# A change to a kernel

A Trainium2 kernel in Tile for eight cores. Each change is traced through the code before it is run; then its result is given, and at the end why.

## The inputs

From the reference program:

~~~python
D_MODEL = 1024
BATCH = 1
SEQ = 512
DEPTH = 2
N_BRANCH = 4
BRANCH_W = 256
SGU_GROUPS = 4
SGU_GD = BRANCH_W // SGU_GROUPS
SGU_CHUNK = 128
ATT_HEADS = 4
ATT_HD = 64
IDX_HEADS = 8
IDX_HD = 64
TOPK_MAX = 256
QBLOCK = 128
ROPE_THETA = 10000.0
MLSTM_HEADS = 4
MLSTM_HD = 64
MLSTM_CHUNK = 128
CONV_WIDTH = 3
D_FF = 4 * D_MODEL
EPS = 1e-6
SPLIT_SIZES = (
    BRANCH_W, BRANCH_W,
    ATT_HEADS * ATT_HD, ATT_HEADS * ATT_HD, ATT_HEADS * ATT_HD,
    IDX_HEADS * IDX_HD, IDX_HD, IDX_HEADS,
    MLSTM_HEADS * MLSTM_HD, MLSTM_HEADS * MLSTM_HD, MLSTM_HEADS * MLSTM_HD, MLSTM_HEADS * MLSTM_HD,
    MLSTM_HEADS, MLSTM_HEADS,
    BRANCH_W, BRANCH_W, BRANCH_W,
    N_BRANCH * D_MODEL,
)
IN_W = sum(SPLIT_SIZES)
kernel_name = "hybrid_gated_parallel_mixers"
_drawn_inputs = setup_float32
def setup_float32(seed: int = 0) -> dict:
    key = jax.random.key(0)
    ks = jax.random.split(key, 20)
    f32 = jnp.float32
    def nrm(k, shape, scale):
        return jax.random.normal(k, shape, f32) * scale
    def gain(k, shape):
        return 1.0 + 0.02 * jax.random.normal(k, shape, f32)
    f_bias = jnp.linspace(3.0, 6.0, MLSTM_HEADS, dtype=f32)[None, :] + 0.1 * jax.random.normal(ks[11], (DEPTH, MLSTM_HEADS), f32)
    return {
        "x": nrm(ks[0], (BATCH, SEQ, D_MODEL), 1.0),
        "ln_mix": gain(ks[1], (DEPTH, D_MODEL)),
        "w_in": nrm(ks[2], (DEPTH, D_MODEL, IN_W), D_MODEL ** -0.5),
        "sgu_norm": gain(ks[3], (DEPTH, BRANCH_W)),
        "sgu_w": nrm(ks[4], (DEPTH, SGU_GROUPS, SGU_CHUNK, SGU_CHUNK), SGU_CHUNK ** -0.5),
        "sgu_b": gain(ks[5], (DEPTH, SGU_GROUPS, SGU_CHUNK)),
        "q_norm": gain(ks[6], (DEPTH, ATT_HD)),
        "k_norm": gain(ks[7], (DEPTH, ATT_HD)),
        "kidx_norm": gain(ks[8], (DEPTH, IDX_HD)),
        "mlstm_i_bias": nrm(ks[10], (DEPTH, MLSTM_HEADS), 0.1),
        "mlstm_f_bias": f_bias,
        "mlstm_norm": gain(ks[12], (DEPTH, MLSTM_HEADS * MLSTM_HD)),
        "conv_w": nrm(ks[13], (DEPTH, CONV_WIDTH, BRANCH_W), CONV_WIDTH ** -0.5),
        "w_branch": nrm(ks[14], (DEPTH, N_BRANCH, BRANCH_W, D_MODEL), BRANCH_W ** -0.5),
        "w_out": nrm(ks[15], (DEPTH, D_MODEL, D_MODEL), D_MODEL ** -0.5),
        "ln_mlp": gain(ks[16], (DEPTH, D_MODEL)),
        "w_up": nrm(ks[17], (DEPTH, D_MODEL, D_FF), D_MODEL ** -0.5),
        "w_down": nrm(ks[18], (DEPTH, D_FF, D_MODEL), D_FF ** -0.5),
    }
def setup_float32(seed=0):
    import zlib
    import numpy as np
    out = dict(_drawn_inputs(seed))
    spreads = {}
    factors = {'sgu_norm': 8.0,
     'sgu_b': 6.31,
     'q_norm': 8.0,
     'k_norm': 8.0,
     'kidx_norm': 6.444,
     'mlstm_i_bias': 8.0,
     'mlstm_norm': 7.934}
    for name, (base, spread) in spreads.items():
        noise = np.random.default_rng([zlib.crc32(name.encode()), seed]).standard_normal(out[name].shape)
        drawn = base * np.exp(spread * noise) if base else spread * noise
        out[name] = __import__('jax').numpy.asarray(drawn.astype(out[name].dtype))
    for name, factor in factors.items():
        out[name] = (out[name] * factor).astype(out[name].dtype)
    return out
def setup_inputs():
    return {k: jnp.asarray(v).astype(jnp.bfloat16) for k, v in setup_float32(0).items()}
~~~

## The kernel

This version passes the check below. Parts that the changes do not touch are left out, as marked.

~~~python
import numpy as np
import concourse.bass as bass
from concourse import mybir
NC8 = 8
F16 = mybir.dt.float16
BF = mybir.dt.bfloat16
F32 = mybir.dt.float32
I16 = mybir.dt.int16
ACT = mybir.ActivationFunctionType
ALU = mybir.AluOpType
AX = mybir.AxisListType
ALL8 = ("core_a", "core_b", "hbm")
# ... lines 13 to 16 left out
NBR = 3664
CW = NBR // 8
# ... lines 19 to 32 left out
def _tables():
# ... lines 34 to 44 left out
    bias = np.zeros((8, 128, 256 + 256 + 128 + 256), np.float32)
    for c in range(8):
# ... lines 47 to 61 left out
        for tt in range(4):
# ... lines 63 to 86 left out
        bias[c, 0:64, 256:512] = np.tile(mb, (1, 4))
# ... lines 88 to 92 left out
def kernel(tc, ins, outs):
    nc = tc.nc
    V, S, G, PE = nc.vector, nc.scalar, nc.gpsimd, nc.tensor
# ... lines 96 to 100 left out
    with contextlib.ExitStack() as st:
        cp = st.enter_context(tc.sbuf_pool(name="const", bufs=1))
        wp = st.enter_context(tc.sbuf_pool(name="wts", bufs=2))
        bp = st.enter_context(tc.sbuf_pool(name="big", bufs=1))
        sp = st.enter_context(tc.sbuf_pool(name="work", bufs=1))
        pb = st.enter_context(tc.psum_pool(name="pbig", bufs=4))
        ps = st.enter_context(tc.psum_pool(name="psml", bufs=4))
        def pbig(shape=(128, 512), dt=F32, name="pbt"):
            return pb.tile(list(shape), dt, name=name, tag="pb")
        def psml(shape, dt=F32, name="pst"):
            return ps.tile(list(shape), dt, name=name, tag="ps")
        pid = nc.sync.partition_id()
        pidv = nc.vector.partition_id()
# ... lines 114 to 120 left out
        id32, ones32 = c32[:, 0:128], c32[:, 128:256]
        jneg, jflag, seg = c32[:, 256:264], c32[:, 264:272], c32[:, 272:304]
        cosT, sinT = c32[:, 306:370], c32[:, 370:434]
        id16, fold16, swap16 = c16[:, 0:128], c16[:, 128:256], c16[:, 256:384]
# ... lines 125 to 136 left out
        ones128 = cp.tile([128, 128], F16, name="ones128")
        V.memset(ones128[:], 1.0)
        ones128 = ones128[:]
# ... lines 140 to 142 left out
        LW = []
        def alloc_w():
# ... lines 145 to 154 left out
            w["gx"] = wp.tile([128, 2], BF, name="gx")
            w["gk"] = wp.tile([128, 1], BF, name="gk")
# ... lines 157 to 160 left out
            w["ifb"] = wp.tile([4, 2], BF, name="ifb")
# ... lines 162 to 168 left out
        def load_small(l, part=0, after=None):
            w = LW[l]
            q = nc.scalar if part == 1 else nc.sync
            if part != 2:
                dep(q.dma_start(out=w["gx"][:, 0:1], in_=ins["ln_mix"][l].rearrange("(p o) -> p o", o=1)), after)
                kx = ins["kidx_norm"][l].rearrange("(p o) -> p o", o=1)
                dep(q.dma_start(out=w["gk"][0:64], in_=kx), after)
                dep(q.dma_start(out=w["gk"][64:96], in_=kx[32:64]), after)
                dep(q.dma_start(out=w["gk"][96:128], in_=kx[0:32]), after)
# ... lines 178 to 180 left out
            dep(q.dma_start(out=w["ifb"][:, 0:1], in_=ins["mlstm_i_bias"][l].rearrange("(p o) -> p o", o=1)), after)
            dep(q.dma_start(out=w["ifb"][:, 1:2], in_=ins["mlstm_f_bias"][l].rearrange("(p o) -> p o", o=1)), after)
            dep(q.dma_start(out=w["gx"][:, 1:2], in_=ins["ln_mlp"][l].rearrange("(p o) -> p o", o=1)), after)
            dep(q.dma_start(out=w["qkg"][:, 0, :], in_=ins["q_norm"][l:l + 1, :].broadcast_to([64, 64])), after)
            dep(q.dma_start(out=w["qkg"][:, 1, :], in_=ins["k_norm"][l:l + 1, :].broadcast_to([64, 64])), after)
            dep(q.dma_start(out=w["sg"][:], in_=ins["sgu_norm"][l:l + 1, :].broadcast_to([64, 256])), after)
            dep(q.dma_start(out=w["mn"][:], in_=ins["mlstm_norm"][l:l + 1, :].broadcast_to([64, 256])), after)
# ... lines 188 to 191 left out
        def load_big(l, names, after=None):
            w = LW[l]
            q = nc.sync
            for n in names:
                if n == "w1":
                    dep(q.dma_start(out=w["w1"][:], in_=ins["w_in"][l, :, bass.ds(pid * CW, CW)].rearrange("(k p) c -> p k c", p=128)), after)
# ... lines 198 to 201 left out
                elif n == "wg":
                    for i in range(4):
                        dep(q.dma_start(out=w["wg"][:, :, i, :], in_=ins["w_in"][l, :, bass.ds(pid * 128 + (NBR + 1024 * i), 128)].rearrange("(k p) c -> p k c", p=128)), after)
# ... lines 205 to 212 left out
        LW.append(alloc_w())
        LW.append(alloc_w())
        load_small(0, 1)
        load_big(0, ["wk"])
        nc.sync.dma_start(out=c16[:], in_=d16[bass.ds(pid, 1)].rearrange("o p f -> (o p) f"))
        nc.sync.dma_start(out=c32[:], in_=d32[bass.ds(pid, 1)].rearrange("o p f -> (o p) f"))
        load_small(0, 2)
        class Block:
# ... lines 221 to 225 left out
                sem = self.cc.sems[self.i]
                self.i += 1
                inc = self.cc.remote_dma_broadcast_einops(dst, src, remote_sem=sem, **kw)
                self.cc.wait_inc(sem, inc, acquire=[dst])
                return self.cc.last_trigger
# ... lines 231 to 236 stand in the diff
            wm = wp.tile([128, 8], F32, name="wm", bufs=1)
            wkv = w["wk"][:, :, 0:64]
            V.tensor_reduce(out=wm[:], in_=wkv, axis=AX.X, op=ALU.add)
            V.tensor_scalar(out=wm[:], in0=wm[:], scalar1=1.0 / 64, scalar2=None, op0=ALU.mult)
            wmb = wm[:].unsqueeze(2).broadcast_to([128, 8, 64])
            V.tensor_tensor(out=wki[:, :, 0:64], in0=wkv, in1=wmb, op=ALU.subtract)
            G.tensor_copy(out=wki[:, :, 64:96], in_=wki[:, :, 32:64])
            G.tensor_copy(out=wki[:, :, 96:128], in_=wki[:, :, 0:32])
            w["wki"] = wki
            wsm = wp.tile([128, 8, 16], BF, name="wsm")
# ... lines 247 to 264 stand in the diff
            sq = wp.tile([64, 2, 64], F16, name="sq")
            bc = lambda a: a.unsqueeze(1).broadcast_to([64, 2, a.shape[1]])
            G.tensor_tensor(out=cq[:], in0=w["qkg"][:], in1=bc(cosd), op=ALU.mult)
            for h in range(2):
                G.tensor_tensor(out=sq[:, :, 32 * h:32 * h + 32], in0=w["qkg"][:, :, 32 - 32 * h:64 - 32 * h],
                                in1=bc(sind[:, 32 * h:32 * h + 32]), op=ALU.mult)
            w["cqg"], w["sqg"] = cq, sq
            sm = wp.tile([64, 4, 128], F16, name="sm", bufs=1)
            V.scalar_tensor_tensor(out=sm[:], in0=w["sw"][:], scalar=0.5, in1=sgmask.unsqueeze(1).broadcast_to([64, 4, 128]),
                                   op0=ALU.mult, op1=ALU.mult)
            pT = psml([64, 4, 2, 64], F16)
            for g in range(4):
                for h in range(2):
                    PE.transpose(pT[:, g, h, :], sm[:, g, 64 * h:64 * h + 64], id16[0:64, 0:64])
            wT = wp.tile([64, 2, 4, 64], F16, name="wT", bufs=1)
            wtm = wp.tile([64, 4, 64], F16, name="wtm", bufs=1)
            V.tensor_scalar(out=wT[:, 0], in0=pT[:, :, 0, :], scalar1=c32[0:64, 304:305], scalar2=None, op0=ALU.mult)
            V.tensor_scalar(out=wtm[:], in0=pT[:, :, 0, :], scalar1=c32[0:64, 305:306], scalar2=None, op0=ALU.mult)
            V.tensor_tensor(out=wT[:, 1], in0=pT[:, :, 1, :], in1=wtm[:], op=ALU.add)
            w["wT"] = wT
            sb = wp.tile([1, 4, 64], BF, name="sb")
            V.tensor_scalar(out=sb[:], in0=w["sbb"][:], scalar1=0.5, scalar2=None, op0=ALU.mult)
            w["sb"] = sb
            mn = wp.tile([64, 256], F32, name="mnh", bufs=1)
            G.tensor_scalar(out=mn[:], in0=w["mn"][:], scalar1=0.5, scalar2=0.0, op0=ALU.mult, op1=ALU.add)
            w["mnh"] = mn
            cw32 = wp.tile([128, 2, 3], F32, name="cw32")
            G.tensor_copy(out=cw32[:], in_=w["cw"][:])
            cwd = wp.tile([128, 2, 3, 128], F16, name="cwd", bufs=1)
            for a_ in range(2):
                for k_ in range(3):
                    S.activation(out=cwd[:, a_, k_, :], in_=id16, func=ACT.Copy, scale=cw32[:, a_, k_:k_ + 1])
            w["cwd"] = cwd
        def perm(ap, tt):
            return ap[:, 128 * tt:128 * tt + 128]
        def warm(n):
            pj = psml([128, 512])
            for _ in range(n):
                PE.matmul(pj[:], lhsT=idbf, rhs=cbf[:, 0:512], start=True, stop=True)
        def new_x():
            X = [bp.tile([128, 8, 256], F16, name="Xh%d" % h) for h in range(2)]
            sta = [sp.tile([128, 8, 2], F32, name="sta%d" % h, bufs=2) for h in range(2)]
            return X, sta
        def xdst(X, sta):
            return [X[0][:], X[1][:], sta[0][:], sta[1][:]]
        def new_h(dt, name, **kw):
            return [bp.tile([128, 256], dt, name=name + str(h), **kw) for h in range(2)]
        def send_x(blk, h, X, xg):
            blk.send(X[h][:], xg[h][:], **AG)
        def send_stats(blk, sta, xcur):
            for h in range(2):
                xq = sp.tile([128, 256], BF, name="xq", bufs=2)
                S.activation(out=xq[:], in_=xcur[h][:], func=ACT.Square)
                pst = psml([128, 2])
                for tt in range(2):
                    PE.matmul(pst[:, tt:tt + 1], lhsT=perm(xq[:], tt), rhs=onesbf[:], start=True, stop=True)
# ... lines 321 to 324 left out
        def stats(sta):
            ss = sp.tile([128, 2], F32, name="ss", bufs=2)
            V.tensor_reduce(out=ss[:], in_=sta[:].rearrange("p r t -> p t r"), axis=AX.X, op=ALU.add)
            ms = sp.tile([128, 2], F32, name="ms", bufs=2)
            V.tensor_scalar(out=ms[:], in0=ss[:], scalar1=1.0 / 1024, scalar2=EPS, op0=ALU.mult, op1=ALU.add)
            rs = rsqrt(ms[:], [128, 2], "rs", bufs=2)
            return ms, rs
        def to16(a, shape, name):
            r = sp.tile(shape, F16, name=name, bufs=2)
# ... lines 334 to 340 stand in the diff
        def rowmm(pr, dg, n=2):
            for tt in range(n):
                PE.matmul(perm(pr, tt), lhsT=ones128, rhs=dg[:, tt, :], start=True, stop=True)
        def rsqrt(ms, shape, name, bufs=1, dt=F32):
            r = sp.tile(shape, dt, name=name, bufs=bufs)
            G.tensor_tensor(out=r[:], in0=ms, in1=mhalf[0:shape[0], 0:shape[1]], op=ALU.pow)
            return r
        act0 = cp.tile([128, 1], F32, name="act0")
        S.activation(out=act0[:], in_=mhalf[:, 0:1], func=ACT.Exp)
        px = psml([128, 4, 128], BF)
# ... lines 351 to 353 left out
        V.tensor_copy(out=gx0[:], in_=LW[0]["gx"][:, 0:1])
        xg = new_h(F16, "xg")
        xs = new_h(F32, "xs")
# ... lines 357 to 360 left out
        G.tensor_copy(out=oh[:], in_=id32[0:4, 0:4].unsqueeze(2).broadcast_to([4, 4, 64]))
        M1i = bp.tile([128, 150], I16, name="M1")
        M1 = M1i[:].bitcast(F16)
        R1i = bp.tile([128, 9, 150], I16, name="R1")
        R1 = R1i[:].bitcast(F16)
        R2 = bp.tile([64, 9, 256], F16, name="R2")
        G.memset(R1i[:, 0, :], 0)
        G.memset(R2[:, 0, :], 0.0)
        v1 = bp.tile([64, 4, 65], F16, name="v1")
        G.memset(v1[:], 1.0)
        qbd = bp.tile([128, 2, 2, 64], F16, name="qbd")
        aqbd = bp.tile([128, 2, 2, 64], F16, name="aqbd")
        iqbd = bp.tile([128, 4, 2, 64], F16, name="iqbd")
        cbd = bp.tile([128, 2, 2, 65], F16, name="cbd")
        G.memset(qbd[:], 0.0)
        G.memset(aqbd[:], 0.0)
        G.memset(iqbd[:], 0.0)
        G.memset(cbd[:], 0.0)
        ET = mybir.EngineType
        st.enter_context(tc.manual_schedule(engines={ET.PE, ET.DVE, ET.Activation, ET.Pool}))
        for l in range(2):
            w = LW[l]
            if l == 0:
                X, sta = new_x()
                bx = Block(xdst(X, sta))
                for h in range(2):
                    send_x(bx, h, X, xg)
# ... lines 388 to 393 stand in the diff
            Qr = Q[:].rearrange("p (r f) -> p r f", r=8)
            Vr = bp.tile([128, 4, 256], F16, name="Vr")
            kTa = bp.tile([128, 8, 128], F16, name="kTa")
            YA = bp.tile([128, 8, 384], F16, name="YA", tag="g8", bufs=2)
            YBA = bp.tile([128, 8, 128], F16, name="YBA")
            ba = Block([Qr, Vr[:], R1i[:, 1:9, :], kTa[:], R2[:, 1:9, :], YA[:], YBA[:]])
            pki = [pbig([128, 256]), pbig([128, 256])]
# ... lines 401 to 481 stand in the diff
                if k0 == 0:
                    pps[tt] = pbig()
# ... lines 484 to 509 stand in the diff
                    S.activation(out=rl[:], in_=pi[:], func=ACT.Relu, scale=rsq[:, 0:1])
# ... lines 511 to 531 stand in the diff
                    PE.matmul(psc2[64 * s:64 * s + 64], lhsT=wsel[:, j, :], rhs=rls[j][:, 256 * s:256 * s + 256], start=(j == 0), stop=(j == 3))
# ... lines 533 to 543 stand in the diff
            def gate(i):
                pg = pbig()
                pgs[i] = pg
                for k in range(8):
# ... lines 548 to 555 stand in the diff
                    cur = sc if r == 0 else scw
                    V.max(out=m8[:, 8 * r:8 * r + 8], in_=cur[:])
                    yield
                    if r < 15:
                        V.match_replace(out=scw[:], in_to_replace=m8[:, 8 * r:8 * r + 8], in_values=cur[:], imm_value=REPL)
                        yield
            tk = topk_steps()
            def T(n=1):
# ... lines 564 to 570 stand in the diff
            bb = sp.tile([4, 64], F32, name="bb")
            V.tensor_tensor_scan(out=bb[:], data0=ones32[0:4, 0:64], data1=lf[:], initial=0.0, op0=ALU.mult, op1=ALU.add)
            T()
            gl = sp.tile([4, 64], F32, name="gl")
            V.tensor_tensor(out=gl[:], in0=ir[:], in1=bb[:], op=ALU.subtract)
            T()
            cm = sp.tile([4, 64], F32, name="cm")
            V.tensor_tensor_scan(out=cm[:], data0=ones32[0:4, 0:64], data1=gl[:], initial=-1e38, op0=ALU.mult, op1=ALU.max)
            T()
            nmc = sp.tile([4, 1], F32, name="nmc")
# ... lines 581 to 597 stand in the diff
            trig = ba.send(Qr, Psend[:], rearrange="R (S j) t f -> S (t j) R f")
            load_big(l, ["wb", "wo"], trig)
            ba.send(Vr[:], Q[:, O_BV:O_BV + 256], repeat="R (t j) c -> S (R j) t c", sizes=dict(t=4, j=16))
            if l == 0:
                prep2(0)
            S.copy(out=v1[:, :, 0:64], in_=Q[:, O_CV:O_CV + 256].rearrange("p (h d) -> p h d", h=4))
            qk2 = sp.tile([64, 512], F32, name="qk2", tag="t2k", bufs=3)
            S.activation(out=qk2[:], in_=Q[:, O_BQ:O_BQ + 512], func=ACT.Square)
            kw = sp.tile([64, 4, 64], F16, name="kw")
            V.tensor_tensor(out=kw[:], in0=Q[:, O_CK:O_CK + 256].rearrange("p (h d) -> p h d", h=4),
                            in1=wkt[:].unsqueeze(2).broadcast_to([64, 4, 64]), op=ALU.mult)
            pdT = psml([128, 6, 64], F16)
            for j in range(6):
                PE.transpose(pdT[:, j, :], Q[:, O_DB + 128 * j:O_DB + 128 * j + 128], id16[0:64, 0:64])
            pst = psml([128, 2, 2, 65])
# ... lines 613 to 616 left out
            ra = sp.tile([64, 2, 4, 64], F16, name="ra", tag="ra")
            rb = sp.tile([64, 2, 4, 64], F16, name="rb", tag="rb")
            V.tensor_tensor(out=ra[:], in0=qks, in1=w["cqg"][:].unsqueeze(2).broadcast_to([64, 2, 4, 64]), op=ALU.mult)
            dT = sp.tile([128, 6, 64], F16, name="dT")
            S.copy(out=dT[:], in_=pdT[:])
            M1s = M1[:, 0:130].rearrange("p (a e) -> p a e", a=2)
            S.copy(out=M1s[0:64], in_=pst[0:64, :, 0, :])
            S.copy(out=M1s[64:128], in_=pst[64:128, :, 1, :])
            for h in range(2):
                V.tensor_tensor(out=rb[:, :, :, 32 * h:32 * h + 32], in0=qks[:, :, :, 32 - 32 * h:64 - 32 * h],
                                in1=w["sqg"][:, :, 32 * h:32 * h + 32].unsqueeze(2).broadcast_to([64, 2, 4, 32]), op=ALU.mult)
            nst = sp.tile([64, 8], F32, name="nst")
            V.tensor_reduce(out=nst[:], in_=qk2[:].rearrange("p (h d) -> p h d", h=8), axis=AX.X, op=ALU.add)
            T()
            nms = sp.tile([64, 8], F32, name="nms")
            V.tensor_scalar(out=nms[:], in0=nst[:], scalar1=1.0 / 64, scalar2=EPS, op0=ALU.mult, op1=ALU.add)
            nrs = rsqrt(nms[:], [64, 8], "nrs", dt=F16)
            zT = sp.tile([128, 2, 66], F16, name="zT")
            V.tensor_tensor(out=zT[:, :, 2:66], in0=dT[:, 2:4], in1=dT[:, 4:6], op=ALU.mult)
            T()
            V.tensor_copy(out=M1[:, 146:150].rearrange("p (a e) -> p a e", a=2), in_=zT[:, :, 64:66])
            V.tensor_tensor(out=ra[:], in0=ra[:], in1=rb[:], op=ALU.add)
            trig = ba.send(R1i[:, 1:9, :], M1i[:], **AG)
            pcq = psml([128, 4, 64], F16)
            for j in range(2):
                PE.transpose(pcq[:, j, :], Q[:, O_CQ + 128 * j:O_CQ + 128 * j + 128], id16[0:64, 0:64])
                PE.transpose(pcq[:, 2 + j, :], Q[:, O_CK + 128 * j:O_CK + 128 * j + 128], id16[0:64, 0:64])
            gate(1)
            gate(2)
            gx2 = sp.tile([64, 512], F32, name="gx2", tag="t2k", bufs=3)
            c0 = 0.7978845608028654
            S.activation(out=gx2[:], in_=Q[:, 0:512], func=ACT.Square, scale=(0.044715 * c0) ** 0.5)
            cqT = sp.tile([128, 4, 64], F16, name="cqT")
            S.activation(out=cqT[:, 0:2], in_=pcq[:, 0:2], func=ACT.Copy, scale=0.125)
            S.copy(out=cqT[:, 2:4], in_=pcq[:, 2:4])
            S.copy(out=qbd[0:64, :, 0, :], in_=cqT[0:64, 0:2])
            S.copy(out=qbd[64:128, :, 1, :], in_=cqT[64:128, 0:2])
            to = sp.tile([64, 256], F32, name="to", tag="t1k", bufs=4)
            S.activation(out=to[:], in_=Q[:, O_CO:O_CO + 256], func=ACT.Tanh, scale=0.5)
            T()
            gin = sp.tile([64, 512], F32, name="gin", tag="t2k", bufs=3)
            V.scalar_tensor_tensor(out=gin[:], in0=gx2[:], scalar=c0, in1=Q[:, 0:512], op0=ALU.add, op1=ALU.mult)
            gth = sp.tile([64, 512], F16, name="gth", tag="gth")
            S.activation(out=gth[:], in_=gin[:], func=ACT.Tanh)
            T()
            qkr = sp.tile([64, 8, 64], F16, name="qkr", tag="qkr")
            V.tensor_tensor(out=qkr[:], in0=ra[:].rearrange("p a h d -> p (a h) d"),
                            in1=nrs[:].unsqueeze(2).broadcast_to([64, 8, 64]), op=ALU.mult)
            pk = psml([128, 4, 64], F16)
            for j in (2, 3, 0, 1):
                PE.transpose(pk[:, j, :], qkr[:, 2 * j:2 * j + 2, :].rearrange("p h d -> p (h d)"), id16[0:64, 0:64])
            Mk = sp.tile([128, 128], F16, name="Mk")
            S.copy(out=Mk[:], in_=pk[:, 2:4, :].rearrange("p a t -> p (a t)"))
            ba.send(kTa[:], Mk[:], **AG)
            S.copy(out=aqbd[0:64, :, 0, :], in_=pk[0:64, 0:2])
            S.copy(out=aqbd[64:128, :, 1, :], in_=pk[64:128, 0:2])
            gact(0)
            pS = psml([64, 2, 128])
            for j in range(2):
                PE.matmul(pS[:, j, :], lhsT=cqT[:, 2 + j, :], rhs=qbd[:, j].rearrange("p a t -> p (a t)"), start=True, stop=True)
            gate(3)
            gact(1)
            T()
            ge = sp.tile([64, 512], F16, name="ge", tag="ge")
            V.scalar_tensor_tensor(out=ge[:], in0=gth[:], scalar=1.0, in1=Q[:, 0:512], op0=ALU.add, op1=ALU.mult)
            junk = sp.tile([64, 256], F32, name="junk", tag="t1k", bufs=4)
            vms = sp.tile([64, 2], F32, name="vms")
            S.activation(out=junk[:], in_=ge[:, 256:512], func=ACT.Square, accum_out=vms[:, 0:1])
            sc8 = R1i[:, 1:9, 130:146].bitcast(F32).rearrange("p r (k h) -> p k h r", k=2)
            be = sp.tile([128, 4, 8], F32, name="be")
            V.tensor_copy(out=be[:], in_=sc8[:, 0])
            T()
            bi = sp.tile([128, 32], F32, name="bi")
            V.tensor_tensor_scan(out=bi[:], data0=seg, data1=be[:].rearrange("p h r -> p (h r)"), initial=0.0, op0=ALU.mult, op1=ALU.add)
            T()
            bs = sp.tile([128, 4, 8], F32, name="bs")
            V.tensor_tensor(out=bs[:], in0=bi[:].rearrange("p (h r) -> p h r", h=4), in1=be[:], op=ALU.subtract)
            V.tensor_tensor(out=be[:], in0=be[:], in1=jflag.unsqueeze(1).broadcast_to([128, 4, 8]), op=ALU.mult)
# ... lines 695 to 697 left out
            V.tensor_reduce(out=bsum[:], in_=be[:], axis=AX.X, op=ALU.add)
            V.tensor_tensor(out=tj[:], in0=tj[:], in1=jneg.unsqueeze(1).broadcast_to([128, 4, 8]), op=ALU.add)
            V.tensor_scalar(out=vms[:, 1:2], in0=vms[:, 0:1], scalar1=1.0 / 256, scalar2=4 * EPS, op0=ALU.mult, op1=ALU.add)
            vrs = rsqrt(vms[:, 1:2], [64, 1], "vrs")
            gp = sp.tile([128, 4], F32, name="gp")
            V.tensor_reduce(out=gp[:], in_=tj[:], axis=AX.X, op=ALU.max)
            T()
            V.tensor_scalar(out=gp[:], in0=gp[:], scalar1=0.0, scalar2=None, op0=ALU.max)
            T()
            V.tensor_tensor(out=tj[:], in0=tj[:], in1=gp[:].unsqueeze(2).broadcast_to([128, 4, 8]), op=ALU.subtract)
            e2 = sp.tile([128, 8, 2], F16, name="e2")
            tjv = tj[:].rearrange("p (a b) r -> p r a b", b=2)
            S.activation(out=e2[0:64], in_=tjv[0:64, :, :, 0], func=ACT.Exp)
            S.activation(out=e2[64:128], in_=tjv[64:128, :, :, 1], func=ACT.Exp)
            mp = sp.tile([4, 4], F32, name="mp")
            V.tensor_tensor(out=mp[:], in0=bsum[0:4], in1=gp[0:4], op=ALU.add)
            T()
            V.tensor_tensor(out=mp[:], in0=mp[:], in1=id32[0:4, 0:4], op=ALU.mult)
            mp4 = sp.tile([4, 1], F32, name="mp4")
            T()
            V.tensor_reduce(out=mp4[:], in_=mp[:], axis=AX.X, op=ALU.add)
            ct = sp.tile([128, 8, 2, 65], F16, name="ct")
            V.tensor_tensor(out=ct[:], in0=R1[:, 1:9, 0:130].rearrange("p r (a e) -> p r a e", a=2),
                            in1=e2[:].unsqueeze(3).broadcast_to([128, 8, 2, 65]), op=ALU.mult)
# ... lines 722 to 724 left out
            S.activation(out=wie[:, 0, :], in_=G_[:], func=ACT.Exp, bias=mp4[:, 0:1])
            T()
            mt = sp.tile([4, 64], F32, name="mt")
            V.tensor_tensor(out=mt[:], in0=G_[:], in1=bb[:], op=ALU.subtract)
            S.activation(out=wie[:, 1, :], in_=mt[:], func=ACT.Exp)
            pe_ = pbig([64, 256])
            PE.matmul(pe_[:], lhsT=idbf[0:64, 0:64], rhs=mbias, start=True, stop=False)
# ... lines 732 to 738 stand in the diff
                PE.matmul(pcs[:].rearrange("p a e -> p (a e)"), lhsT=id16, rhs=ct[:, r].rearrange("p a e -> p (a e)"), start=(r == 0), stop=(r == 7))
            pwi = psml([64, 2, 4])
            for a in range(2):
                PE.transpose(pwi[:, a, :], wie[:, a, :], id32[0:4, 0:4])
            S.copy(out=cbd[0:64, :, 0, :], in_=pcs[0:64])
            S.copy(out=cbd[64:128, :, 1, :], in_=pcs[64:128])
            so = sp.tile([64, 256], F32, name="so", tag="t1k", bufs=4)
            V.scalar_tensor_tensor(out=so[:], in0=to[:], scalar=1.0, in1=w["mnh"][:], op0=ALU.add, op1=ALU.mult)
# ... lines 747 to 749 left out
            T()
            At = sp.tile([64, 4, 64], F16, name="At")
            V.tensor_tensor(out=At[:].rearrange("p h t -> p (h t)"), in0=pS[:].rearrange("p a t -> p (a t)"), in1=E_[:], op=ALU.mult)
            pia = psml([64, 4, 65])
            for h in range(4):
                PE.matmul(pia[:, h, :], lhsT=At[:, h, :], rhs=v1[:, h, :], start=True, stop=True)
            pin = psml([64, 4, 65])
# ... lines 757 to 763 left out
            V.tensor_tensor(out=tot[:], in0=pin[:], in1=wt[:, 0, :].unsqueeze(2).broadcast_to([64, 4, 65]), op=ALU.mult)
            T()
            V.tensor_tensor(out=tot[:], in0=pia[:], in1=tot[:], op=ALU.add)
            T()
            den = sp.tile([64, 4], F32, name="den")
            V.scalar_tensor_tensor(out=den[:], in0=tot[:, :, 64], scalar=-1.0, in1=tot[:, :, 64], op0=ALU.mult, op1=ALU.max)
            T()
            V.tensor_tensor(out=den[:], in0=den[:], in1=wt[:, 1, :], op=ALU.max)
            rec = sp.tile([64, 4], F32, name="rec")
            T()
            V.reciprocal(out=rec[:], in_=den[:])
            T()
            hc = sp.tile([64, 4, 64], F32, name="hc", tag="t1k", bufs=4)
            V.tensor_tensor(out=hc[:], in0=tot[:, :, 0:64], in1=rec[:].unsqueeze(2).broadcast_to([64, 4, 64]), op=ALU.mult)
            hq = sp.tile([64, 4, 64], F32, name="hq", tag="t1k", bufs=4)
            S.activation(out=hq[:], in_=hc[:], func=ACT.Square)
            YS = bp.tile([128, 6, 64], F16, name="YS")
            prev = sp.tile([64, 256], F16, name="prev")
            V.tensor_copy(out=zT[:, :, 0:2].unsqueeze(1), in_=R1[:, bass.ds(pidv, 1), 146:150].rearrange("p o (a e) -> p o a e", a=2))
            V.tensor_copy(out=prev[:].unsqueeze(1), in_=R2[:, bass.ds(pidv, 1), :])
# ... lines 784 to 786 left out
            V.tensor_reduce(out=hm[:], in_=hq[:], axis=AX.X, op=ALU.add)
            T()
            V.tensor_scalar(out=hm[:], in0=hm[:], scalar1=1.0 / 64, scalar2=EPS, op0=ALU.mult, op1=ALU.add)
            hr = rsqrt(hm[:], [64, 4], "hr")
            pgu = psml([128, 2, 64], F16)
            for j in range(2):
                PE.transpose(pgu[:, j, :], ge[:, 128 * j:128 * j + 128], id16[0:64, 0:64])
            guT = sp.tile([128, 2, 64], F16, name="guT")
            S.copy(out=guT[:], in_=pgu[:])
            pzc = psml([128, 2, 64])
# ... lines 797 to 799 left out
            pm = psml([128, 2, 64])
# ... lines 801 to 866 left out
            for j in range(2):
# ... lines 868 to 878 left out
                S.copy(out=YB[0:64, j, :], in_=po[0:64, 0:64])
                S.copy(out=YB[64:128, j, :], in_=po[64:128, 64:128])
# ... lines 881 to 884 left out
            g4 = lambda n, dt: [bp.tile([128, 8, 256], dt, name=n + str(h), tag="g4", bufs=4) for h in range(2)]
# ... lines 886 to 889 left out
            Ms = new_h(F16, "Ms")
# ... lines 891 to 893 left out
            V.tensor_tensor(out=mm[:, 0, :], in0=mm[:, 0, :], in1=mm[:, 3, :], op=ALU.add)
            V.tensor_tensor(out=mm[:, 0, :], in0=mm[:, 0, :], in1=mm[:, 2, :], op=ALU.add)
            xsg = new_h(F32, "xsg")
            for h in range(2):
                S.activation(out=xsg[h][:], in_=xs[h][:], func=ACT.Copy, scale=w["gx32"][:, 1:2])
            for h in range(2):
                pz4 = pbig([128, 256])
# ... lines 901 to 903 left out
                V.scalar_tensor_tensor(out=mm[:, 1, hsl], in0=TG[:, 1, hsl], scalar=1.0, in1=pz4[:], op0=ALU.add, op1=ALU.mult)
                V.tensor_tensor(out=Ms[h][:], in0=mm[:, 0, hsl], in1=mm[:, 1, hsl], op=ALU.add)
                trig = bm.send(MA[h][:], Ms[h][:], **AG)
            warm(4)
            x1, xg = new_h(F32, "x1"), new_h(F16, "xg")
            for h in range(2):
                pw_ = pbig([128, 256])
                for k in range(8):
                    PE.matmul(pw_[:], lhsT=w["wo"][:, k, :], rhs=MA[h][:, k, :], start=(k == 0), stop=(k == 7))
                V.scalar_tensor_tensor(out=xg[h][:], in0=pw_[:], scalar=w["gx32"][:, 2:3], in1=xsg[h][:], op0=ALU.mult, op1=ALU.add)
                V.scalar_tensor_tensor(out=x1[h][:], in0=pw_[:], scalar=0.5, in1=xs[h][:], op0=ALU.mult, op1=ALU.add)
                send_x(bm, h, X2, xg)
            trig = send_stats(bm, sta2, x1)
# ... lines 917 to 919 left out
            U = [bp.tile([128, 4, 256], BF, name="U%d" % h, tag="U", bufs=2) for h in range(2)]
            R2b = new_h(F32, "R2b")
            dg2 = []
            for h in range(2):
                ms2, rs2 = stats(sta2[h])
                dg2.append(mkdiag(rs2[:]))
            def r2row(h):
                pr2 = psml([128, 256])
                rowmm(pr2[:], dg2[h])
                S.copy(out=R2b[h][:], in_=pr2[:])
            pus = []
            def relu2(i):
# ... lines 932 to 934 left out
                S.activation(out=U[h][:, f, :], in_=ur[:], func=ACT.Square)
            for h in range(2):
                for f in range(4):
                    pu = pbig([128, 256])
                    for k in range(8):
                        PE.matmul(pu[:], lhsT=w["wu"][:, k, 128 * f:128 * f + 128], rhs=X2[h][:, k, :], start=(k == 0), stop=(k == 7))
                    if h == 0 and f in (1, 3):
                        r2row(f // 2)
                    pus.append((h, f, pu))
                    if h == 1 or f > 0:
# ... lines 945 to 951 stand in the diff
                    for e in range(2):
                        for f in range(4):
                            PE.matmul(pd_[:, e, :], lhsT=w["wd"][:, f, 256 * d + 128 * e:256 * d + 128 * e + 128], rhs=U[h][:, f, :], start=(f == 0), stop=(f == 3))
                    if d % 2 == 0:
                        S.copy(out=DS[h][:, 2 * d:2 * d + 2, :], in_=pd_[:])
                    else:
                        V.tensor_copy(out=DS[h][:, 2 * d:2 * d + 2, :], in_=pd_[:])
                bm.send(DR[h][:], DS[h][:], rearrange="R p S f -> S p R f")
# ... lines 960 to 967 stand in the diff
                xg, xs = new_h(F16, "xg"), new_h(F32, "xs")
            else:
                OA = [bp.tile([128, 2, 8, 128], BF, name="OA%d" % h, tag="g4", bufs=4) for h in range(2)]
                bx = Block([OA[0][:], OA[1][:]])
            for h in range(2):
                pf = pbig([128, 256])
                for r in range(8):
                    PE.matmul(pf[:], lhsT=idbf, rhs=DR[h][:, r, :], start=(r == 0), stop=(r == 7))
                if l == 0:
                    V.scalar_tensor_tensor(out=xg[h][:], in0=pf[:], scalar=LW[1]["gx32"][:, 0:1], in1=x1g[h][:], op0=ALU.mult, op1=ALU.add)
                    V.tensor_tensor(out=xs[h][:], in0=pf[:], in1=x1[h][:], op=ALU.add)
                    send_x(bx, h, X, xg)
                    if h == 1:
                        trig = send_stats(bx, sta, xs)
                else:
                    xo = sp.tile([128, 256], BF, name="xo", bufs=2)
                    V.tensor_tensor(out=xo[:], in0=pf[:], in1=x1[h][:], op=ALU.add)
                    pot = psml([128, 2, 128], BF)
# ... lines 986 to 998 left out
~~~

## The check

Each version is built for the chip and then run in the instruction-level simulator with its race detector on. The run must end, and the outputs must be finite and agree with the reference within bounds. A version can fail by a data race, a semaphore race, a deadlock, NaN or inf, wrong values, a read of memory that it has not written, or a refusal by the build. The simulator fills memory that was never written with NaN and refuses most reads of bytes that still belong to an earlier tile. Tile gives a tile its slot at its first write; tiles of one tag take their slots in the order in which the code first writes them, while other ready work may be reordered; a deadlock over slots is found when the kernel is built.

## Change 1, to the kernel above

~~~diff
--- before.py
+++ after.py
@@ -231,6 +231,18 @@
             def close(self):
                 self.cm.__exit__(None, None, None)
         AG = dict(repeat="R p f -> S p R f")
+        def prep0(l):
+            w = LW[l]
+            gk32 = wp.tile([128, 1], F32, name="gk32")
+            G.tensor_scalar(out=gk32[:], in0=w["gk"][:], scalar1=0.125, scalar2=0.0, op0=ALU.mult, op1=ALU.add)
+            w["gk32"] = gk32
+            gx32 = wp.tile([128, 3], F32, name="gx32")
+            G.tensor_copy(out=gx32[:, 0:2], in_=w["gx"][:])
+            G.tensor_scalar(out=gx32[:, 2:3], in0=w["gx"][:, 1:2], scalar1=0.5, scalar2=0.0, op0=ALU.mult, op1=ALU.add)
+            w["gx32"] = gx32
+            ifb = wp.tile([4, 2], F32, name="ifb32")
+            G.tensor_copy(out=ifb[:], in_=w["ifb"][:])
+            w["ifb32"] = ifb
         def prep(l):
             w = LW[l]
             wki = wp.tile([128, 8, 128], F16, name="wki", bufs=1)
@@ -247,18 +259,10 @@
             G.tensor_copy(out=wsm[:, :, 0:8], in_=w["wk"][:, :, 64:72])
             G.tensor_copy(out=wsm[:, :, 8:16], in_=w["wf"][:])
             w["wsm"] = wsm
-            gk32 = wp.tile([128, 1], F32, name="gk32")
-            G.tensor_scalar(out=gk32[:], in0=w["gk"][:], scalar1=0.125, scalar2=0.0, op0=ALU.mult, op1=ALU.add)
+            gk32 = w["gk32"]
             csg = wp.tile([128, 512], F32, name="csg", bufs=1)
             S.activation(out=csg[:], in_=cs16, func=ACT.Copy, scale=gk32[:, 0:1])
             w["csg"] = csg
-            gx32 = wp.tile([128, 3], F32, name="gx32")
-            G.tensor_copy(out=gx32[:, 0:2], in_=w["gx"][:])
-            G.tensor_scalar(out=gx32[:, 2:3], in0=w["gx"][:, 1:2], scalar1=0.5, scalar2=0.0, op0=ALU.mult, op1=ALU.add)
-            w["gx32"] = gx32
-            ifb = wp.tile([4, 2], F32, name="ifb32")
-            G.tensor_copy(out=ifb[:], in_=w["ifb"][:])
-            w["ifb32"] = ifb
         def prep2(l):
             w = LW[l]
             cq = wp.tile([64, 2, 64], F16, name="cq")
@@ -334,7 +338,7 @@
             V.tensor_copy(out=r[:], in_=a)
             return r
         def mkdiag(vals, n=2):
-            dg = sp.tile([128, n, 128], F16, name="dg", bufs=4)
+            dg = sp.tile([128, n, 128], F16, name="dg", bufs=2)
             for tt in range(n):
                 S.activation(out=dg[:, tt, :], in_=id16, func=ACT.Copy, scale=vals[:, tt:tt + 1])
             return dg
@@ -388,6 +392,7 @@
                 trig = send_stats(bx, sta, xs)
                 bx.close()
                 load_big(0, ["wq", "w1", "wg", "wu", "wd"], trig)
+                prep0(0)
                 prep(0)
                 warm(4)
             Q = bp.tile([64, NBR], F16, name="Q")
@@ -401,81 +406,81 @@
             Xo = bp.tile([128, 8, 64], F16, name="Xo")
             sqk = [sp.tile([64, 256], BF, name="sqk%d" % h) for h in range(2)]
             kit = sp.tile([128, 512], F16, name="kit", tag="gth")
-            mss, rss, rs16, vm, dgr = [], [], [], [], []
+            rss, rs16, vm = [], [], []
             for h in range(2):
                 for k in range(8):
                     PE.matmul(pki[h][:], lhsT=w["wki"][:, k, :], rhs=X[h][:, k, :], start=(k == 0), stop=(k == 7))
-                for k0 in range(1):
-                    V.tensor_copy(out=Xo[:, :, 32 * h:32 * h + 32].rearrange("p k (t j) -> p k t j", t=2),
-                                  in_=X[h][:].rearrange("p k (t s j) -> p k t s j", t=2, s=8)[:, :, :, bass.ds(pidv, 1), :].rearrange("p k t o j -> p k t (o j)"))
+                V.tensor_copy(out=Xo[:, :, 32 * h:32 * h + 32].rearrange("p k (t j) -> p k t j", t=2),
+                              in_=X[h][:].rearrange("p k (t s j) -> p k t s j", t=2, s=8)[:, :, :, bass.ds(pidv, 1), :].rearrange("p k t o j -> p k t (o j)"))
+            for h in range(2):
                 ms, rs = stats(sta[h])
-                mss.append(ms)
                 rss.append(rs)
-                S.activation(out=sqk[h][:], in_=pki[h][0:64, :], func=ACT.Square)
-                V.tensor_tensor(out=kit[:, 256 * h:256 * h + 256], in0=pki[h][:], in1=w["csg"][:, 256 * h:256 * h + 256], op=ALU.mult)
-                rs16.append(to16(rs[:], [128, 2], "rs16"))
                 v_ = sp.tile([128, 2], F32, name="vm", bufs=2)
                 V.tensor_scalar(out=v_[:], in0=ms[:], scalar1=EPS, scalar2=None, op0=ALU.mult)
                 vm.append(v_)
-                dgr.append(mkdiag(rs[:]))
+            for h in range(2):
+                V.tensor_tensor(out=kit[:, 256 * h:256 * h + 256], in0=pki[h][:], in1=w["csg"][:, 256 * h:256 * h + 256], op=ALU.mult)
+                S.activation(out=sqk[h][:], in_=pki[h][0:64, :], func=ACT.Square)
+            for h in range(2):
+                rs16.append(to16(rss[h][:], [128, 2], "rs16"))
             def rs_t(tt):
                 return rss[tt // 2][:, tt % 2:tt % 2 + 1]
             pown = psml([64, 16])
             for k in range(8):
                 PE.matmul(pown[:], lhsT=Xo[:, k, :], rhs=w["wsm"][:, k, :], start=(k == 0), stop=(k == 7))
             pqi = psml([128, 4, 64])
-            def qproj(j):
+            for j in range(4):
                 for k in range(8):
                     PE.matmul(pqi[:, j, :], lhsT=w["wq"][:, k, 128 * j:128 * j + 128], rhs=Xo[:, k, :], start=(k == 0), stop=(k == 7))
-            qproj(0)
-            qproj(1)
+            qiF = sp.tile([128, 4, 64], F16, name="qiF")
+            S.copy(out=qiF[:], in_=pqi[:])
+            qa = sp.tile([128, 4, 64], F32, name="qa", tag="ra")
+            qb = sp.tile([128, 4, 64], F32, name="qb", tag="rb")
+            V.tensor_tensor(out=qa[:], in0=pqi[:], in1=cosT.unsqueeze(1).broadcast_to([128, 4, 64]), op=ALU.mult)
             prs = psml([128, 1])
             for tt in range(4):
                 PE.matmul(prs[:], lhsT=sel16[:, tt, :], rhs=rs16[tt // 2][:, tt % 2:tt % 2 + 1], start=(tt == 0), stop=(tt == 3))
             pv = psml([128, 4])
             for tt in range(4):
                 PE.matmul(pv[:, tt:tt + 1], lhsT=perm(sqk[tt // 2][:], tt % 2), rhs=onesbf[0:64], start=True, stop=True)
+            pkd = pbig()
+            PE.matmul(pkd[:], lhsT=fold16, rhs=kit[:], start=True, stop=True)
             vk = sp.tile([128, 4], F32, name="vk")
             for h in range(2):
                 V.scalar_tensor_tensor(out=vk[:, 2 * h:2 * h + 2], in0=pv[:, 2 * h:2 * h + 2], scalar=1.0 / 64, in1=vm[h][:], op0=ALU.mult, op1=ALU.add)
-            rk = rsqrt(vk[:], [128, 4], "rk")
+            rk = rsqrt(vk[:], [128, 4], "rk", dt=F16)
+            dgr = sp.tile([128, 4, 128], F16, name="dgr", tag="E_")
+            for h in range(2):
+                G.tensor_tensor(out=dgr[:, 2 * h:2 * h + 2], in0=id16.unsqueeze(1).broadcast_to([128, 2, 128]),
+                                in1=rs16[h][:].unsqueeze(2).broadcast_to([128, 2, 128]), op=ALU.mult)
             rsq = sp.tile([128, 1], F32, name="rsq")
             V.tensor_copy(out=rsq[:], in_=prs[:])
             own = sp.tile([64, 16], F32, name="own")
             V.tensor_scalar(out=own[:], in0=pown[:], scalar1=rsq[0:64, 0:1], scalar2=None, op0=ALU.mult)
+            psw = psml([128, 4, 64], name="psw")
+            PE.matmul(psw[:].rearrange("p j t -> p (j t)"), lhsT=swap16, rhs=qiF[:].rearrange("p j t -> p (j t)"), start=True, stop=True)
+            V.tensor_tensor(out=qb[:], in0=psw[:], in1=sinT.unsqueeze(1).broadcast_to([128, 4, 64]), op=ALU.mult)
             wi16 = sp.tile([64, 8], F16, name="wi16")
             V.tensor_copy(out=wi16[:], in_=own[:, 0:8])
-            pkd = pbig()
-            PE.matmul(pkd[:], lhsT=fold16, rhs=kit[:], start=True, stop=True)
             kid = sp.tile([128, 512], F16, name="kid", tag="ge")
-            qproj(2)
-            qproj(3)
-            qiF = sp.tile([128, 4, 64], F16, name="qiF")
-            S.copy(out=qiF[:], in_=pqi[:])
             S.copy(out=kid[:], in_=pkd[:])
-            dgk = [mkdiag(rk[:, 2 * h:2 * h + 2]) for h in range(2)]
-            qa = sp.tile([128, 4, 64], F32, name="qa", tag="ra")
-            qb = sp.tile([128, 4, 64], F32, name="qb", tag="rb")
-            V.tensor_tensor(out=qa[:], in0=pqi[:], in1=cosT.unsqueeze(1).broadcast_to([128, 4, 64]), op=ALU.mult)
+            V.tensor_tensor(out=iqbd[0:64, :, 0, :], in0=qa[0:64], in1=qb[0:64], op=ALU.add)
+            V.tensor_tensor(out=iqbd[64:128, :, 1, :], in0=qa[64:128], in1=qb[64:128], op=ALU.add)
             pw = psml([128, 8])
             PE.matmul(pw[:], lhsT=dup16, rhs=wi16[:], start=True, stop=True)
-            prb = pbig()
-            for h in range(2):
-                rowmm(prb[:, 256 * h:256 * h + 256], dgr[h])
-            psw = psml([128, 4, 64])
-            PE.matmul(psw[:].rearrange("p j t -> p (j t)"), lhsT=swap16, rhs=qiF[:].rearrange("p j t -> p (j t)"), start=True, stop=True)
+            pif = psml([4, 2, 64])
+            PE.transpose(pif[:, 0, :], own[:, 8:12], id32[0:64, 0:64])
+            PE.transpose(pif[:, 1, :], own[:, 12:16], id32[0:64, 0:64])
             wcol = sp.tile([128, 4], F16, name="wcol")
             pwv = pw[:].rearrange("p (j h) -> p j h", h=2)
             V.tensor_copy(out=wcol[0:64], in_=pwv[0:64, :, 0])
             V.tensor_copy(out=wcol[64:128], in_=pwv[64:128, :, 1])
-            V.tensor_tensor(out=qb[:], in0=psw[:], in1=sinT.unsqueeze(1).broadcast_to([128, 4, 64]), op=ALU.mult)
-            V.tensor_tensor(out=iqbd[0:64, :, 0, :], in0=qa[0:64], in1=qb[0:64], op=ALU.add)
-            V.tensor_tensor(out=iqbd[64:128, :, 1, :], in0=qa[64:128], in1=qb[64:128], op=ALU.add)
+            dgk = sp.tile([128, 4, 128], F16, name="dgk", tag="scw")
+            V.tensor_tensor(out=dgk[:], in0=id16.unsqueeze(1).broadcast_to([128, 4, 128]),
+                            in1=rk[:].unsqueeze(2).broadcast_to([128, 4, 128]), op=ALU.mult)
             wsel = sp.tile([128, 4, 64], F16, name="wsel")
             V.tensor_tensor(out=wsel[:], in0=row16.unsqueeze(1).broadcast_to([128, 4, 64]),
                             in1=wcol[:].unsqueeze(2).broadcast_to([128, 4, 64]), op=ALU.mult)
-            Rb = bp.tile([128, 512], F16, name="Rb")
-            S.copy(out=Rb[:], in_=prb[:])
             Psend = bp.tile([128, 4, CW], F16, name="Psend", tag="s4")
             pps = {}
             def proj(tt, k0=0, k1=8):
@@ -484,26 +489,19 @@
                 pp = pps[tt]
                 for k in range(k0, k1):
                     PE.matmul(pp[:, 0:CW], lhsT=perm(X[tt // 2][:, k, :], tt % 2), rhs=w["w1"][:, k, :], start=(k == 0), stop=(k == 7))
-                if k1 < 8:
-                    return
-                S.activation(out=Psend[:, tt, :], in_=pp[:, 0:CW], func=ACT.Copy, scale=rs_t(tt))
+            def pevac(tt):
+                S.activation(out=Psend[:, tt, :], in_=pps[tt][:, 0:CW], func=ACT.Copy, scale=rs_t(tt))
             H = bp.tile([128, 8, 512], F16, name="H", tag="g8", bufs=2)
+            Rb = bp.tile([128, 512], F16, name="Rb")
             def hmul(i, eng=V):
                 h, k0 = i // 2, 4 * (i % 2)
                 eng.tensor_tensor(out=H[:, k0:k0 + 4, 256 * h:256 * h + 256], in0=X[h][:, k0:k0 + 4, :],
                                   in1=Rb[:, 256 * h:256 * h + 256].unsqueeze(1).broadcast_to([128, 4, 256]), op=ALU.mult)
-            hmul(2, G)
-            hmul(3, G)
-            pif = psml([4, 2, 64])
-            PE.transpose(pif[:, 0, :], own[:, 8:12], id32[0:64, 0:64])
-            PE.transpose(pif[:, 1, :], own[:, 12:16], id32[0:64, 0:64])
-            proj(0, 0, 4)
+            proj(0)
             prk = psml([128, 512])
-            for h in range(2):
-                rowmm(prk[:, 256 * h:256 * h + 256], dgk[h])
             rls = []
             for j in range(4):
-                pi = pbig()
+                pi = pbig() if j < 2 else psml([128, 512])
                 PE.matmul(pi[:], lhsT=iqbd[:, j].rearrange("p h t -> p (h t)"), rhs=kid[:], start=True, stop=True)
                 rl = sp.tile([128, 512], F16, name="rl", tag="rl", bufs=4)
                 if j % 2 == 0:
@@ -511,21 +509,19 @@
                 else:
                     V.tensor_scalar(out=rl[:], in0=pi[:], scalar1=0.0, scalar2=rsq[:, 0:1], op0=ALU.max, op1=ALU.mult)
                 rls.append(rl)
-            ir = sp.tile([4, 64], F32, name="ir")
-            fr = sp.tile([4, 64], F32, name="fr")
-            V.tensor_scalar(out=fr[:], in0=pif[:, 1, :], scalar1=w["ifb32"][:, 1:2], scalar2=None, op0=ALU.add)
-            V.tensor_scalar(out=ir[:], in0=pif[:, 0, :], scalar1=w["ifb32"][:, 0:1], scalar2=None, op0=ALU.add)
-            na = sp.tile([4, 64], F32, name="na")
-            V.scalar_tensor_tensor(out=na[:], in0=fr[:], scalar=-1.0, in1=fr[:], op0=ALU.mult, op1=ALU.min)
+                if j == 1:
+                    ir = sp.tile([4, 64], F32, name="ir")
+                    fr = sp.tile([4, 64], F32, name="fr")
+                    V.tensor_scalar(out=fr[:], in0=pif[:, 1, :], scalar1=w["ifb32"][:, 1:2], scalar2=None, op0=ALU.add)
+                    V.tensor_scalar(out=ir[:], in0=pif[:, 0, :], scalar1=w["ifb32"][:, 0:1], scalar2=None, op0=ALU.add)
+            for tt in range(4):
+                PE.matmul(perm(prk[:], tt), lhsT=ones128, rhs=dgk[:, tt, :], start=True, stop=True)
             RK = sp.tile([128, 256], F32, name="RK")
             S.copy(out=RK[0:64], in_=prk[0:64, 0:256])
             S.copy(out=RK[64:128], in_=prk[64:128, 256:512])
-            ea = sp.tile([4, 64], F32, name="ea")
-            S.activation(out=ea[:], in_=na[:], func=ACT.Exp)
-            la = sp.tile([4, 64], F32, name="la")
-            S.activation(out=la[:], in_=ea[:], func=ACT.Ln, bias=1.0)
-            dmy = sp.tile([4, 1], F32, name="dmy")
-            S.activation(out=dmy[:], in_=id32[0:4, 0:1], func=ACT.Exp)
+            na = sp.tile([4, 64], F32, name="na")
+            V.scalar_tensor_tensor(out=na[:], in0=fr[:], scalar=-1.0, in1=fr[:], op0=ALU.mult, op1=ALU.min)
+            proj(1, 0, 4)
             psc2 = psml([128, 256])
             for j in range(4):
                 for s in range(2):
@@ -533,11 +529,23 @@
             sc = sp.tile([128, 256], F32, name="sc")
             V.tensor_tensor(out=sc[:], in0=psc2[:], in1=RK[:], op=ALU.mult)
             V.tensor_tensor(out=sc[:], in0=sc[:], in1=cbias, op=ALU.add)
-            hmul(0)
-            hmul(1)
-            proj(0, 4, 8)
-            proj(1)
+            prb = psml([128, 512])
+            for tt in range(4):
+                PE.matmul(perm(prb[:], tt), lhsT=ones128, rhs=dgr[:, tt, :], start=True, stop=True)
+            S.copy(out=Rb[:], in_=prb[:])
+            hmul(2, G)
+            hmul(3, G)
+            ea = sp.tile([4, 64], F32, name="ea")
+            S.activation(out=ea[:], in_=na[:], func=ACT.Exp)
+            la = sp.tile([4, 64], F32, name="la")
+            S.activation(out=la[:], in_=ea[:], func=ACT.Ln, bias=1.0)
+            pevac(0)
+            dmy = sp.tile([4, 1], F32, name="dmy")
+            S.activation(out=dmy[:], in_=id32[0:4, 0:1], func=ACT.Exp)
+            proj(1, 4, 8)
+            pevac(1)
             proj(2)
+            pevac(2)
             proj(3)
             TG = bp.tile([128, 4, 512], F16, name="TG")
             pgs = {}
@@ -548,8 +556,7 @@
                     PE.matmul(pg[:], lhsT=w["wg"][:, k, i, :], rhs=H[:, k, :], start=(k == 0), stop=(k == 7))
             def gact(i):
                 S.activation(out=TG[:, i, :], in_=pgs[i][:], func=ACT.Tanh, scale=0.5)
-            gate(0)
-            scw = sp.tile([128, 256], F32, name="scw")
+            scw = sp.tile([128, 256], F32, name="scw", tag="scw")
             m8 = sp.tile([128, 128], F32, name="m8")
             def topk_steps():
                 for r in range(16):
@@ -564,7 +571,11 @@
                 for _ in range(n):
                     next(tk, None)
             T()
-            T(3)
+            T(2)
+            hmul(0)
+            T(2)
+            hmul(1)
+            T(2)
             lf = sp.tile([4, 64], F32, name="lf")
             V.scalar_tensor_tensor(out=lf[:], in0=fr[:], scalar=0.0, in1=la[:], op0=ALU.min, op1=ALU.subtract)
             T()
@@ -581,17 +592,18 @@
             V.tensor_scalar(out=nmc[:], in0=cm[:, 63:64], scalar1=-1.0, scalar2=None, op0=ALU.mult)
             wk = sp.tile([4, 64], F32, name="wk")
             S.activation(out=wk[:], in_=gl[:], func=ACT.Exp, bias=nmc[:, 0:1])
+            pevac(3)
             dd = sp.tile([4, 8], F32, name="dd")
             V.tensor_scalar(out=dd[:, 0:4], in0=id32[0:4, 0:4], scalar1=bb[:, 63:64], scalar2=None, op0=ALU.mult)
             V.tensor_scalar(out=dd[:, 4:8], in0=id32[0:4, 0:4], scalar1=cm[:, 63:64], scalar2=None, op0=ALU.mult)
-            T()
-            T()
+            T(3)
             pwk = psml([64, 4])
             PE.transpose(pwk[:], wk[:], id32[0:4, 0:4])
             wkt = sp.tile([64, 4], F16, name="wkt")
             V.tensor_copy(out=wkt[:], in_=pwk[:])
             psc = psml([128, 8])
             PE.matmul(psc[:], lhsT=ones32[0:4, :], rhs=dd[:], start=True, stop=True)
+            gate(0)
             T()
             V.tensor_copy(out=M1i[:, 130:146].bitcast(F32), in_=psc[:])
             T()
@@ -732,7 +744,7 @@
             PE.matmul(pe_[:], lhsT=gl[:], rhs=oh[:].rearrange("p a t -> p (a t)"), start=False, stop=False)
             for h in range(4):
                 PE.matmul(pe_[:, 64 * h:64 * h + 64], lhsT=oh[:, h, :], rhs=G_[:], start=False, stop=(h == 3))
-            E_ = sp.tile([64, 256], F32, name="E_")
+            E_ = sp.tile([64, 256], F32, name="E_", tag="E_")
             S.activation(out=E_[:], in_=pe_[:], func=ACT.Exp)
             pcs = psml([128, 2, 65])
             for r in range(8):
@@ -945,7 +957,11 @@
                         relu2(len(pus) - 2)
             relu2(7)
             DS = [bp.tile([128, 8, 256], BF, name="DS%d" % h, tag="g8", bufs=2) for h in range(2)]
-            x1g = new_h(F32, "x1g", tag="x1g")
+            x1g = [bp.tile([128, 256], F32, name="x1g%d" % h, tag="xsg%d" % h) for h in range(2)]
+            if l == 0:
+                prep0(1)
+                for h_ in range(2):
+                    S.activation(out=x1g[h_][:], in_=x1[h_][:], func=ACT.Copy, scale=LW[1]["gx32"][:, 0:1])
             for h in range(2):
                 for d in range(4):
                     pd_ = pbig([128, 2, 256])
@@ -960,8 +976,6 @@
             bm.close()
             if l == 0:
                 prep(1)
-                for h_ in range(2):
-                    S.activation(out=x1g[h_][:], in_=x1[h_][:], func=ACT.Copy, scale=LW[1]["gx32"][:, 0:1])
             if l == 0:
                 X, sta = new_x()
                 bx = Block(xdst(X, sta))
~~~

### Trace

1. Hunks in order.
   - `prep0(l)` is new. It takes the writes of `gk32`, `gx32` and `ifb32` (pool `wts`) out of `prep`.
   - `prep` reads `w["gk32"]`.
   - `mkdiag`'s tag `dg` drops from 4 bufs to 2.
   - `prep0(0)` is called before `prep(0)`.
   - The index and projection section is reordered. `dgr` goes into tag `E_`, `dgk` into tag `scw`, `rk` becomes F16, two of four `pi` and also `prb` move to tag `ps`, `Rb` is filled later, and evacuation is split off as `pevac`.
   - The `T` counts and the placing of `hmul` and `gate(0)` change.
   - `E_` and `scw` get explicit tags.
   - `x1g` moves to tags `xsg0`/`xsg1`. `prep0(1)` and the `x1g` writes move ahead of the `DS` loop.

2. Who writes `gk32`, `gx32` and `ifb32` before their first read? For l=0, `prep0(0)` precedes `prep(0)`, whose `gk32 = w["gk32"]` finds the name. For l=1, `prep0(1)` runs inside `if l == 0:` ahead of both `scale=LW[1]["gx32"][:, 0:1]` and `prep(1)`. Each name is written once per layer with `bufs=2` from the pool, so two tiles fit two slots. The names close.

3. Does `prep0(1)` run before its inputs `gx`, `gk` and `ifb` of layer 1 are loaded in code order? The lines it now precedes are the `DS` loop, `bm.send(DR...)` and `bm.close()`. All of them are printed and hold no load, so whatever load preceded `prep(1)` also precedes `prep0(1)`. A new chain does arise: the `DS` copies on `S` stand behind the `x1g` activations, which wait for `gx32` and so for that small load. If the load were queued behind a weight load needing the `wd` slot, on a queue held to code order, a cycle could form. The call site and the `wd` buffer count are left out, so nothing printed shows it. `load_small` has an `after` edge, and the candidate trigger, `trig = send_stats(bm, sta2, x1)`, comes earlier than the `DS` loop.

4. Does `x1g` clobber `xsg`? `new_h(F32, "xsg")` names its tiles `xsg0` and `xsg1` in a pool of one buffer. The new tiles ask for those tags, with the same shape and type. Last reads of `xsg` are `in1=xsg[h][:]` in the `xg` operations, earlier on `V` than `x1` and hence than the write of `x1g`. Layer 1's `xsg` comes after the reads `in1=x1g[h][:]`. If a default tag were not the name, `xsg0` would only be a new tag of 1024 bytes. Two separate tags also let both activations on `S` run before the `DS` copies without one waiting for the final `xg`. With one shared slot, the second would have blocked the copies for ever. This closes on `tag="xsg%d" % h`.

5. Do two `dg` buffers suffice? `dgr` and `dgk` no longer call `mkdiag`. The printed caller left is `dg2`, with h=0 and h=1, exactly two live tiles. `rowmm(pr2[:], dg2[h])` reads both before the next layer's pair.

6. Tag `E_`, one buffer: `dgr` is 4·128·2 = 1024 bytes and `E_` is 256·4 = 1024 bytes. `dgr` is read by the four `prb` matmuls. `E_` is written by `S` after `pe_`, and `PE` issues `pe_` after `prb`. Layer 1's `dgr` waits for the read of `E_` in `At`, which is earlier code. Tag `scw`: `dgk` has 1024 bytes, read by the `prk` matmuls. `scw` is first written in `match_replace` inside `topk_steps`, whose input `sc` needs `RK` and so `prk`. No circular wait.

7. Tag `pb`, four slots, engines held to code order. First writes run `pki0, pki1, pkd, pps0, pi0, pi1, pps1, pps2, pps3, pg0`. At `pi0`, `kit` and `sqk` have already released both `pki`. At `pps1`, `kid` has released `pkd`. At `pps2`, `pps0`, `pps1` and perhaps `pi1` are held, and the reads of `pi` precede it anyway. At `pps3`, `pevac(0)` through `pevac(2)` stand earlier. `pg0` may meet `pps3`, whose `pevac(3)` stands before `gate(0)`. Later `pg0`, `pg1` and `pg2` are live; `gact(0)` precedes `gate(3)`, and `gact(1)` precedes `pe_`. At no point does a tile need a slot whose last read lies later in code.

8. Tag `ps`, four slots. `pown, pqi, prs, pv` fill them. `psw` is fifth, and before it stand `qiF` and `qa` (release `pqi`), `vk` (releases `pv`), `rsq` and `own`. None depends on `psw`. Then `psw, pw, pif`. `prk = psml(...)` is called before the `pi` loop but first written after it, so `pi2` and `pi3` take slots first. By then `qb` and `wcol` have released `psw` and `pw`. `pif` is released by `fr` and `ir` at `j == 1`, before `V` reaches `pi3`. `prk` is therefore at most the fourth tile with `pif, pi2, pi3`. `psc2` follows once `pif` is free, and `prb` once `pi2` and `pi3` are read; those reads precede. No cycle.

9. Can `S` and `V` collide on a bank? Both read `pki[h]`, in `sqk` and `kit`, and both read `pqi`. The Trainium skill's PSUM page says reads by two engines of one bank and quadrant collide. Each pair reads one tile, and Tile serialises same-bank accesses of two engines. `prk` and `prb` are 2 KiB each, a whole bank, in tiles of their own.

10. Four matmuls with `start=True` into slices of one bank: does the clearing hurt? The PSUM page of the Trainium skill says the clear affects bits, not data. Each slice is a finished single-matmul group, so earlier columns keep their values. The `pqi` groups also finish one after another.

11. Values. Formerly `dg` was `id16` times an fp32 scale, rounded to F16. Now `rs16` and `rk` are rounded first and multiplied by 1 or 0, which gives the same F16 number. `rsqrt(..., dt=F16)` uses `tile(shape, dt)`, as `nrs` does. Magnitudes: `vk` is the mean square of centred projections, of order one, so F16 holds `rk`. Indices: `dgk[:, tt]` lands in columns 128·tt, the places `rowmm` filled. `RK` reads columns 0–255 and 256–511 unchanged.

12. New `G` operands: `id16` and `rs16` are SBUF, so the ban on GpSimd with PSUM is respected. `V` reads `id16` and `rk`, both SBUF at partition 0 and 128 rows, so the two-quadrant hazard does not arise.

13. `Rb`: formerly copied before `hmul(2, G)`. Now `S.copy(out=Rb[:], in_=prb[:])` still precedes `hmul(2, G)`, `hmul(3, G)`, `hmul(0)` and `hmul(1)`. The four calls cover both halves of `k` and `h`, and all precede `gate(0)`.

14. `Psend`: are all four parts written before the send? `pevac(0)`, `(1)`, `(2)` and then `(3)` after `wk` all stand before `ba.send(Qr, Psend[:]...)`. For tt=1 the accumulation is split by `proj(1, 0, 4)` and `proj(1, 4, 8)`. `k0 == 0` allocates once; start at k=0 and stop at k=7. Between them `PE` writes other tiles, hence other banks, so the partial sum stands. `pevac(3)` waits on `wk`, whose chain never needs `Psend`.

15. Top-k: T runs 7 steps where it ran 4, then T(3) replaces two. Steps only move earlier. `next(tk, None)` tolerates exhaustion, so `m8` receives the same sequence.

16. Weighing: buffer space shrinks (`dg`, `x1g` and the diagonals share), names resolve, and both PSUM tags drain in code order. The riskiest new access is the read of `LW[1]["gx32"]` ahead of the `DS` loop. It is closed by `prep0(1)` directly above it, with the residue that the load's place is left out. The shared one-buffer tags close on the `prb` and `prk` matmuls standing before `E_` and `scw`. The forecast is a pass, with a slot or queue deadlock as the main remaining risk.

Verdict before the run: it passes the check (chance of passing: 86 in 100).

### Result

The version passed the check.

## Why change 1 passed

A near version deadlocked:

~~~text
concourse.bass_interp.DeadlockException: Deadlock detected!
Tile x1g1_1200 (needed by I-1209, InstActivation from kernel.py::964) is waiting for a slot of tag 'x1g' of pool 'big' (bufs=1); all of that tag's slots are held by x1g0_1199.
Tile pbt_1272 (needed by I-1273, InstMatmult from kernel.py::970) is waiting for a slot of tag 'pb' of pool 'pbig' (bufs=4); all of that tag's slots are held by pbt_1210, pbt_1230, pbt_1252, pbt_1262.
If the tiles on a line above must be live at the same time, raise bufs= for their tag or give some of them another tag.
[cut]
~~~

From that version to this one:

~~~diff
--- before.py
+++ after.py
@@ -958,5 +958,5 @@
             relu2(7)
             DS = [bp.tile([128, 8, 256], BF, name="DS%d" % h, tag="g8", bufs=2) for h in range(2)]
-            x1g = new_h(F32, "x1g", tag="x1g")
+            x1g = [bp.tile([128, 256], F32, name="x1g%d" % h, tag="xsg%d" % h) for h in range(2)]
             if l == 0:
                 prep0(1)
~~~

The likeliest place to break was `x1g`. The change moves both writes, `S.activation(out=x1g[h_][:], ...)`, ahead of the `DS` loop on the code-ordered `S` queue. With `new_h(F32, "x1g", tag="x1g")` both tiles share one slot of `big`, whose default is `bufs=1`. `x1g0` is released only after its read in `xg[h][:]`, `in1=x1g[h][:]`, which needs `pf`, hence `DR`, hence the sent `DS`. Half of `DS` comes from `S.copy(out=DS[h][:, 2 * d:2 * d + 2, :], in_=pd_[:])`, queued on `S` behind the second activation. That activation waits for the slot, so the circle closes.

The message says this: `x1g1_1200` waits while `x1g0_1199` holds tag `x1g`. The second line, four held `pb` slots, is likely the consequence: `pd_` tiles pile up because `S` never reaches its copies.

The passing version gives each half its own tag, `tag="xsg%d" % h`. The earlier holders `xsg0` and `xsg1` are last read in `in1=xsg[h][:]`, before `x1` is complete, so both slots are free when needed. In the kernel before the change the shared tag did no harm, because the activations stood after the `DS` loop and `bm.close()`; `x1g1` then held up no `DS` copy.

On a chip. No chip run of this version is shown, and a pass in the simulator leaves that open.

The trace in hindsight. The forecast was right. Step 4 decided it: it states that one shared slot "would have blocked the copies for ever", which is what the near version did, and names the two tags as the cure. It did not spell out the return path through `DR` and `pf`.



Step 3 rested on the left-out call of `load_small` for layer 1; the pass settles that doubt for the build. The pass also settles the slot doubts of steps 6 to 8.

To carry over. When writes to single-buffer tiles are moved ahead of a loop on a code-ordered engine, check that no slot they need is released only by a read depending on that loop's later work on the same engine; tiles live together need separate slots.
